# A change to a kernel

A Trainium2 kernel in raw Bass. Each change is traced through the code before it is run; then its result is given, and at the end why.

## The inputs

From the reference program:

~~~python
D_MODEL = 1024
BATCH = 1
SEQ = 1024
DEPTH = 1
SSM_WIDTH = 512
SSM_GROUP = 16
SSM_GROUPS = SSM_WIDTH // SSM_GROUP
SSM_STATE = 64
STEP_MIN = 0.001
STEP_MAX = 0.1
RET_HEADS = 4
RET_DK = 128
RET_DV = 256
RET_QK_WIDTH = RET_HEADS * RET_DK
RET_V_WIDTH = RET_HEADS * RET_DV
RET_CHUNK = 128
ROPE_BASE = 10000.0
D_FF = 4 * D_MODEL
EPS = 1e-6
IN_WIDTH = SSM_WIDTH + 2 * RET_QK_WIDTH + 2 * RET_V_WIDTH + 2 * D_MODEL
IN_SPLITS = (
    SSM_WIDTH,
    SSM_WIDTH + RET_QK_WIDTH,
    SSM_WIDTH + 2 * RET_QK_WIDTH,
    SSM_WIDTH + 2 * RET_QK_WIDTH + RET_V_WIDTH,
    SSM_WIDTH + 2 * RET_QK_WIDTH + 2 * RET_V_WIDTH,
    SSM_WIDTH + 2 * RET_QK_WIDTH + 2 * RET_V_WIDTH + D_MODEL,
)
kernel_name = "hybrid_s5_retention_gated_trunk"
_drawn_inputs = setup_inputs
def setup_inputs(seed: int = 0) -> dict:
    key = jax.random.key(seed)
    ks = jax.random.split(key, 24)
    f32 = jnp.float32
    nrm = lambda k, shape, scale: jax.random.normal(k, shape, f32) * scale
    G, P, C = SSM_GROUPS, SSM_STATE, SSM_GROUP
    x = jax.random.normal(ks[0], (BATCH, SEQ, D_MODEL), f32)
    w_in = nrm(ks[1], (DEPTH, D_MODEL, IN_WIDTH), D_MODEL ** -0.5)
    lam_re = -0.5 + nrm(ks[2], (DEPTH, G, P), 0.01)
    lam_im = math.pi * jnp.broadcast_to(jnp.arange(P, dtype=f32), (DEPTH, G, P)) + nrm(ks[3], (DEPTH, G, P), 0.01)
    b_re = nrm(ks[4], (DEPTH, G, P, C), (2.0 * C) ** -0.5)
    b_im = nrm(ks[5], (DEPTH, G, P, C), (2.0 * C) ** -0.5)
    c_re = nrm(ks[6], (DEPTH, G, C, P), (2.0 * P) ** -0.5)
    c_im = nrm(ks[7], (DEPTH, G, C, P), (2.0 * P) ** -0.5)
    d_skip = nrm(ks[8], (DEPTH, SSM_WIDTH), 1.0)
    log_step = jax.random.uniform(ks[9], (DEPTH, G), f32, math.log(STEP_MIN), math.log(STEP_MAX))
    w_glu = nrm(ks[10], (DEPTH, SSM_WIDTH, SSM_WIDTH), SSM_WIDTH ** -0.5)
    b_glu = nrm(ks[11], (DEPTH, SSM_WIDTH), 0.01)
    w_proj_ssm = nrm(ks[12], (DEPTH, SSM_WIDTH, D_MODEL), SSM_WIDTH ** -0.5)
    w_proj_ret = nrm(ks[13], (DEPTH, RET_V_WIDTH, D_MODEL), RET_V_WIDTH ** -0.5)
    w_out = nrm(ks[14], (DEPTH, D_MODEL, D_MODEL), D_MODEL ** -0.5)
    norm_mix = 1.0 + nrm(ks[15], (DEPTH, D_MODEL), 0.02)
    norm_mlp = 1.0 + nrm(ks[16], (DEPTH, D_MODEL), 0.02)
    w_up = nrm(ks[17], (DEPTH, D_MODEL, D_FF), D_MODEL ** -0.5)
    w_down = nrm(ks[18], (DEPTH, D_FF, D_MODEL), D_FF ** -0.5)
    norm_final = 1.0 + nrm(ks[19], (D_MODEL,), 0.02)
    return {"x": x, "w_in": w_in, "lam_re": lam_re, "lam_im": lam_im,
            "b_re": b_re, "b_im": b_im, "c_re": c_re, "c_im": c_im,
            "d_skip": d_skip, "log_step": log_step, "w_glu": w_glu, "b_glu": b_glu,
            "w_proj_ssm": w_proj_ssm, "w_proj_ret": w_proj_ret, "w_out": w_out,
            "norm_mix": norm_mix, "norm_mlp": norm_mlp, "w_up": w_up, "w_down": w_down,
            "norm_final": norm_final}
def setup_inputs(seed=0):
    import zlib
    import numpy as np
    out = dict(_drawn_inputs(seed))
    spreads = {}
    factors = {'lam_re': 64.0,
     'lam_im': 37.744,
     'b_re': 52.496,
     'b_im': 53.168,
     'c_re': 53.048,
     'c_im': 53.04,
     'log_step': 38.336,
     'b_glu': 45.957,
     'norm_mix': 3.938,
     'norm_mlp': 3.286,
     'norm_final': 8.182}
    for name, (base, spread) in spreads.items():
        noise = np.random.default_rng([zlib.crc32(name.encode()), seed]).standard_normal(out[name].shape)
        drawn = base * np.exp(spread * noise) if base else spread * noise
        out[name] = __import__('jax').numpy.asarray(drawn.astype(out[name].dtype))
    for name, factor in factors.items():
        out[name] = (out[name] * factor).astype(out[name].dtype)
    return out
~~~

## The kernel

This version passes the check below. Parts that the changes do not touch are left out, as marked.

~~~python
from contextlib import ExitStack
import concourse.bass as bass
from concourse import mybir
F32 = mybir.dt.float32
F32R = mybir.dt.float32r
BF16 = mybir.dt.bfloat16
I32 = mybir.dt.int32
ALU = mybir.AluOpType
ACT = mybir.ActivationFunctionType
P = 128
SEQ = 1024
D = 1024
KT = D // P
NCH = SEQ // P
HALF = 512
FF = 4096
FB = 512
N_FB = FF // FB
SSM = 512
GROUPS, STATE, CH = 32, 64, 16
T = P // CH
NT = SEQ // T
MT = SSM // P
PAIRS = GROUPS // 2
QP = PAIRS // MT
GB = 2 * QP
# ... lines 27 to 32 stand in the diff
COL_G = COL_V + HEADS * DV
COL_GATE = COL_G + HEADS * DV
LD_U, LD_GATE, LD_GLU, LD_PA, LD_RET, LD_PB, LD_OUT, LD_MLP = 0, 4, 20, 22, 26, 50, 58, 66
# ... lines 36 to 41 stand in the diff
    import math
# ... lines 43 to 56 left out
        self.eng, self.sem, self.n, self.off, self.mark = eng, sem, 0, 0, 0
    def link(self, ins):
        self.n += 1
        ins.then_inc(self.sem, 1)
        self.eng.wait_ge(self.sem, self.off + self.n)
# ... lines 62 to 67 left out
def build(nc, t):
    with ExitStack() as ctx:
        def sb(name, shape, dt=F32, where=ctx):
            return where.enter_context(nc.sbuf_tensor(name, shape, dt))
# ... lines 72 to 79 stand in the diff
        with ExitStack() as r:
            z_hi = sb("z_hi", [P, KT, SEQ], F32R, r)
            z_lo = sb("z_lo", [P, KT, SEQ], F32R, r)
        with ExitStack() as r:
            h_res = sb("h_res", [P, NCH, D], F32, r)
            hid_hi = sb("hid_hi", [P, FB // P, SEQ], F32R, r)
            hid_lo = sb("hid_lo", [P, FB // P, SEQ], F32R, r)
        ctx.enter_context(nc.sbuf_tensor("region1", [P, 2 * KT * SEQ], F32))
# ... lines 88 to 92 left out
        pwr = sb("pwr", [P, T + 1, PAIRS], F32, ph)
        pwi = sb("pwi", [P, T + 1, PAIRS], F32, ph)
        rpr = sb("rpr", [P, T, PAIRS], F32, ph)
        rpi = sb("rpi", [P, T, PAIRS], F32, ph)
        p8r = sb("p8r", [P, T, PAIRS], F32, ph)
        p8i = sb("p8i", [P, T, PAIRS], F32, ph)
        p64r = sb("p64r", [P, 4, PAIRS], F32, ph)
        p64i = sb("p64i", [P, 4, PAIRS], F32, ph)
# ... lines 101 to 106 left out
        y_raw = sb("y_raw", [P, MT, SEQ], F32, ph)
        with ExitStack() as r:
# ... lines 109 to 112 left out
            ss1 = sb("ss1", [P, NCH], F32, r)
            rs1 = sb("rs1", [P, NCH], F32, r)
# ... lines 115 to 121 stand in the diff
            toep = sb("toep", [P, GB, P], F32, r)
# ... lines 123 to 126 left out
            abt = sb("abt", [P, 2, QP, P], F32, r)
            hst = sb("hst", [P, 2, QP, NT + 1], F32, r)
            y_blk = sb("y_blk", [P, GB, NT], F32, r)
            u_back = sb("u_back", [P, SEQ], F32, r)
            ta = sb("ta", [P, SEQ], F32, r)
            tb = sb("tb", [P, SEQ], F32, r)
            gate_t = sb("gate_t", [P, 2, HALF], F32, r)
# ... lines 134 to 141 stand in the diff
            gam = sb("gam", [P, 3 * HEADS], F32, r)
# ... lines 143 to 158 left out
            yb_raw = sb("yb_raw", [P, KT, SEQ], F32, r)
# ... lines 160 to 164 left out
            rs2 = sb("rs2", [P, NCH], F32, r)
# ... lines 166 to 175 left out
        acc = ctx.enter_context(nc.psum_tensor("acc", [P, 4, HALF], F32))
        aux = ctx.enter_context(nc.psum_tensor("aux", [P, 4, HALF], F32))
        u_dram = nc.dram_tensor("u_dram", (MT, P, T, NT), F32, kind="Internal").ap()
        y_dram = nc.dram_tensor("y_dram", (MT, P, T, NT), F32, kind="Internal").ap()
        gate_dram = nc.dram_tensor("gate_dram", (2 * KT, P, SEQ), F32, kind="Internal").ap()
        ma_dram = nc.dram_tensor("ma_dram", (KT, P, SEQ), F32, kind="Internal").ap()
# ... lines 182 to 190 left out
        w_ready = sem("w_ready")
        out_ready = sem("out_ready")
        out_free = sem("out_free")
        hi_done = sem("hi_done")
        lo_done = sem("lo_done")
# ... lines 196 to 198 left out
        ss_done = sem("ss_done")
# ... lines 200 to 207 left out
        ab_turned = sem("ab_turned")
        ab_ready = sem("ab_ready")
        kern = sem("kern")
        kern_ready = sem("kern_ready")
        toep_in = sem("toep_in")
# ... lines 213 to 217 left out
        y_sent = sem("y_sent")
        y_back = sem("y_back")
        gelu_arg = sem("gelu_arg")
        gelu_sig = sem("gelu_sig")
# ... lines 222 to 229 stand in the diff
        qkt_ready = sem("qkt_ready")
# ... lines 231 to 238 left out
        yb_stored = sem("yb_stored")
# ... lines 240 to 249 left out
        squared = sem("squared")
# ... lines 251 to 256 stand in the diff
        @block.sync
        def _(sp):
            def load(n, src, k=2, waits=None):
# ... lines 260 to 325 left out
            with sp.Fori(0, N_FB) as f:
# ... lines 327 to 329 left out
                for i in range(4):
                    n = LD_MLP + 4 + i
                    load(n, w_dn[:, bass.ds(f * (FB // P) + i, 1), :], k=1, waits=(f * 8 + (n - 1), n % 2))
            sp.wait_ge(w_ready, LD_MLP + 8 * N_FB)
# ... lines 334 to 340 stand in the diff
        def _(pool):
# ... lines 342 to 384 left out
            with pool.Fori(0, N_FB) as f:
                for b in range(2):
                    for i in range(4):
# ... lines 388 to 393 stand in the diff
                nc.tensor.matmul(out, s_hi, m_hi_, start=first, stop=False)
                nc.tensor.matmul(out, s_hi, m_lo_, start=False, stop=False)
                return nc.tensor.matmul(out, s_lo, m_hi_, start=False, stop=last)
            def wait_bank(n):
                pe.wait_ge(out_free, n - 3)
# ... lines 399 to 409 left out
            def quad(n0, slot, units, a_hi, a_lo, half, w_wait, a_wait=None, hooks={}):
                for k in range(units):
# ... lines 412 to 415 left out
                    for m in range(4):
                        if k == 0 and n0 >= 4:
                            wait_bank(n0 + m)
                        mm = three(acc[:, (n0 + m) % 4, :], w_hi[:, slot, k, m * P:(m + 1) * P],
                                   w_lo[:, slot, k, m * P:(m + 1) * P], a_hi[:, k, half * HALF:(half + 1) * HALF],
# ... lines 421 to 428 stand in the diff
                    n = 2 * c + b
                    if n >= 4:
                        pe.wait_ge(z_normed, n - 3)
                    for q in range(4):
                        k = 4 * b + q
# ... lines 434 to 443 stand in the diff
                features(OUT_U + MT + m, GR_U % 2, KT, m * P, z_hi, z_lo, 1)
            pe.wait_ge(par_in, 16 * 16)
            pe.wait_ge(z_normed, 2 * NCH)
            for ri in range(2):
# ... lines 448 to 454 stand in the diff
                    slot = (GR_GATE + o // 4) % 2
                    wg = [w[:, slot, 0:4, :].rearrange("p u (a c) -> p (u a) c", a=2) for w in (w_hi, w_lo)]
                    cs = slice(d % 2 * P, (d % 2 + 1) * P)
                    pe.wait_ge(out_free, b * 8 + (n - 3))
                    for k in range(KT):
                        if o % 4 == 0 and k % 4 == 0:
                            pe.wait_ge(w_ready, b * 4 + (LD_GATE + o // 4 * 2 + k // 4 + 1))
                        mm = three(acc[:, n % 4, :], wg[0][:, k, cs], wg[1][:, k, cs],
                                   z_hi[:, k, half * HALF:(half + 1) * HALF],
                                   z_lo[:, k, half * HALF:(half + 1) * HALF], k == 0, k == KT - 1)
                    mm.then_inc(out_ready, 1)
# ... lines 466 to 493 left out
                def outputs():
# ... lines 495 to 504 left out
                                              hst[rows, 1, q, 0:NT], start=False, stop=True)
# ... lines 506 to 522 stand in the diff
            for j in range(2):
# ... lines 524 to 543 left out
            def qkv_part(h, c, k):
# ... lines 545 to 547 left out
                if c == 0 and k % 2 == 0:
                    pe.wait_ge(w_ready, h * 6 + (LD_RET + 2 + k // 2 + 1))
                mm = three(acc[:, n % 4, :], z_hi[:, k, c * P:(c + 1) * P], z_lo[:, k, c * P:(c + 1) * P],
# ... lines 551 to 556 stand in the diff
                def turn_qk(c):
# ... lines 558 to 583 left out
                for s in range(NCH + 3):
                    for k in range(KT):
                        if s < NCH:
                            qkv_part(h, s, k)
                        elif more:
# ... lines 589 to 594 stand in the diff
                            attend(s - 2)
# ... lines 596 to 599 left out
                if more:
# ... lines 601 to 606 stand in the diff
            with pe.Fori(0, HEADS - 1) as h:
                head(h, True)
            head(HEADS - 1, False)
            for j in range(2):
# ... lines 611 to 621 stand in the diff
                                       w_lo[:, slot, k, d * P:(d + 1) * P], z_hi[:, k, half * HALF:(half + 1) * HALF],
                                       z_lo[:, k, half * HALF:(half + 1) * HALF], k == 0, k == KT - 1)
                        mm.then_inc(out_ready, 1)
            def turn_z2(c):
                pe.wait_ge(diag2_made, c + 1)
                for b in range(2):
                    n = 2 * c + b
                    if n >= 4:
                        pe.wait_ge(z2_normed, n - 3)
                    for q in range(4):
                        k = 4 * b + q
                        mm = nc.tensor.matmul(aux[:, n % 4, q * P:(q + 1) * P], h_res[:, c, k * P:(k + 1) * P],
                                              diag2[:], start=True, stop=True)
                    mm.then_inc(z2_turned, 1)
            for j in range(2):
                for c in range(NCH):
# ... lines 638 to 640 left out
                    for k in range(KT):
                        if n == OUT_OUT:
                            pe.wait_ge(lo_done, SP_M + 2 * k + 2)
                        if c == 0 and k % 2 == 0:
# ... lines 645 to 660 stand in the diff
                        for k in range(KT):
                            if half == 0 and q == 0 and k % 2 == 0:
                                pe.wait_ge(w_ready, f * 8 + (LD_MLP + k // 2 + 1))
# ... lines 664 to 667 left out
                for j in range(2):
                    for c in range(NCH):
# ... lines 670 to 674 left out
                        for q in range(FB // P):
                            if j == 0 and c == 0:
                                pe.wait_ge(w_ready, f * 8 + (LD_MLP + 4 + q + 1))
                            mm = three(acc[:, n % 4, :], hid_hi[:, q, c * P:(c + 1) * P],
# ... lines 679 to 684 stand in the diff
                nc.scalar.activation(dst, src, ACT.Copy).then_inc(hi_done, 1)
            def square_x(c):
                act.wait_ge(x_ready[c], 16)
                if c >= 1:
                    act.wait_ge(ss_done, c)
                nc.scalar.activation(x_junk[:], x_in[:, c, :], ACT.Square, accum_out=ss1[:, c:c + 1])\
                  .then_inc(ss_done, 1)
            for c in range(4):
                square_x(c)
            for c in range(NCH):
                for b in range(2):
                    n = 2 * c + b
# ... lines 697 to 705 stand in the diff
# ... lines 706 to 720 left out
            def load_u(b):
                for j in range(T):
# ... lines 723 to 729 stand in the diff
                    if o >= 2:
                        act.wait_ge(gate_sent[o % 2], b * 64 + 16 * (o // 2))
                    nc.scalar.activation(gate_t[:, o % 2, :], acc[:, o % 4, :], ACT.Sigmoid).then_inc(out_free, 1)
                    act.wait_ge(out_free, b * 8 + (OUT_GATE + o + 1))
                    act.dma_start(gate_dram[bass.ds(b * 4 + d, 1), :, half * HALF:(half + 1) * HALF]
                                  .rearrange("a p s -> p (a s)"), gate_t[:, o % 2, :]).then_inc(gate_sent[o % 2], 16)
                def store_y():
                    act.wait_ge(y_prod, b + 1)
                    nc.scalar.activation(y_blk[:].rearrange("p (q e) s -> p e q s", e=2),
                                         aux[:, 2:4, :].rearrange("p e (q s) -> p e q s", q=QP), ACT.Copy)\
                      .then_inc(y_copied, 1)
                    act.wait_ge(y_copied, b + 1)
# ... lines 742 to 785 stand in the diff
                for m in range(MT):
                    n = half * MT + m
                    act.wait_ge(out_ready, OUT_GLU + n + 1)
# ... lines 789 to 800 left out
# ... lines 801 to 817 stand in the diff
                n = OUT_RET + c
                act.wait_ge(out_ready, h * 16 + (n + 1))
                act.wait_ge(out_free, h * 16 + (n - 1))
                nc.scalar.activation(sig_t[:, c % 2, :], acc[:, n % 4, 0:DV], ACT.Sigmoid).then_inc(sig_g, 1)
            def head(h, more):
# ... lines 823 to 843 left out
                def take_qkt(c):
# ... lines 845 to 850 stand in the diff
# ... lines 851 to 853 left out
                    if 2 <= s <= NCH + 1:
# ... lines 855 to 876 stand in the diff
# ... lines 877 to 911 left out
            def mlp_block(f):
                act.wait_ge(out_free, f * 24 + OUT_MLP)
                for n in range(8):
                    half, q = n // 4, n % 4
                    act.wait_ge(out_ready, f * 24 + (OUT_MLP + n + 1))
                    act.wait_ge(lo_done, f * 8 + (SP_HID + n - 1))
                    nc.scalar.activation(relu[:, n % 2, :], acc[:, n % 4, :], ACT.Relu).then_inc(out_free, 1)
                    if n >= 1:
                        hidden_hi(f, n - 1)
                hidden_hi(f, 7)
# ... lines 922 to 928 left out
            for c in range(NCH):
                act.wait_ge(out_free, OUT_MLP + 24 * (N_FB - 1) + 16 + c + 1)
                if c >= 1:
# ... lines 932 to 937 stand in the diff
            link = ch.link
            V = nc.vector
            def lo_split(dst, src, hi):
                V.tensor_tensor(dst, src, hi.bitcast(F32), ALU.subtract).then_inc(lo_done, 1)
            def rstd(dst, a, width):
# ... lines 943 to 948 left out
                for step in range(3):
                    if w == 1:
                        link(V.scalar_tensor_tensor(out=y2, in0=y, scalar=m, in1=y, op0=ALU.mult, op1=ALU.mult))
                    else:
                        link(V.tensor_tensor(y2, y, y, ALU.mult))
# ... lines 954 to 962 stand in the diff
                for b in range(2):
                    n = 2 * c + b
                    dve.wait_ge(z_turned, n + 1)
                    if n >= 4:
                        dve.wait_ge(lo_done, SP_Z + n - 3)
                    V.tensor_tensor(z_tmp[:, n % 4, :].rearrange("p (k s) -> p k s", k=4),
                                    aux[:, n % 4, :].rearrange("p (k s) -> p k s", k=4),
                                    nmix[:, 4 * b:4 * b + 4].unsqueeze(2).broadcast_to([P, 4, P]), ALU.mult)\
                     .then_inc(z_normed, 1)
            def lo_z(c):
                for b in range(2):
                    n = 2 * c + b
                    dve.wait_ge(hi_done, SP_Z + n + 1)
                    lo_split(z_lo[:, 4 * b:4 * b + 4, c * P:(c + 1) * P],
# ... lines 977 to 995 stand in the diff
                if name not in slot_of:
                    slot_of[name] = len(slot_of)
                return coef[:, slot_of[name], :]
# ... lines 999 to 1003 left out
            def tt(dst, a, b, op):
                link(V.tensor_tensor(dst, a, b, op))
# ... lines 1006 to 1072 left out
            step, mag, ang = cf("step"), cf("mag"), cf("ang")
# ... lines 1074 to 1079 stand in the diff
            link(V.memset(pwr[:, 0, :], 1.0))
# ... lines 1081 to 1102 left out
            tt(bbr[:], bbr[:], bbi[:], ALU.subtract)
# ... lines 1104 to 1131 stand in the diff
            def prepare(b):
# ... lines 1133 to 1156 left out
            def scan(b):
# ... lines 1158 to 1163 left out
                def mac(dst, ar, ai, x, shape, n, last=False):
# ... lines 1165 to 1174 left out
                    ins = V.tensor_tensor(dst, dst, t1, ALU.add)
# ... lines 1176 to 1222 left out
            for half in range(2):
# ... lines 1224 to 1229 left out
                for m in range(MT):
                    n = half * MT + m
# ... lines 1232 to 1240 stand in the diff
                dve.wait_ge(sig_g, h * 8 + (c + 1))
                V.tensor_tensor(silu_g[:, c, :], acc[:, n % 4, 0:DV], sig_t[:, c % 2, :], ALU.mult)\
                 .then_inc(out_free, 1)
            def head(h, more):
                def cnt(c):
                    return h * 8 + (c + 1)
                def rotate(c):
# ... lines 1248 to 1253 left out
                    for a, dst in ((0, rot[:, 0, :, :]),
                                   (1, kvk[:, c % 2, :].rearrange("p (b d) -> p b d", b=2))):
                        V.tensor_tensor(dst[:, 0, :], rc[:, a, 0, :], rsn[:, a, 1, :], ALU.subtract)
                        ins = V.tensor_tensor(dst[:, 1, :], rsn[:, a, 0, :], rc[:, a, 1, :], ALU.add)
# ... lines 1258 to 1262 left out
                def norm_o(c):
# ... lines 1264 to 1270 left out
                    rstd(ors[:, 0:1], oss[:, c % 2:c % 2 + 1], DV)
# ... lines 1272 to 1277 stand in the diff
                    if s >= 2:
# ... lines 1279 to 1291 stand in the diff
                ch.enter(h, PER_HEAD)
# ... lines 1293 to 1301 stand in the diff
                hs = slice(half * HALF, (half + 1) * HALF)
                dve.wait_ge(out_ready, OUT_PB + n + 1)
# ... lines 1304 to 1342 left out
            def mlp_block(f, last):
# ... lines 1344 to 1352 left out
                for j in range(2):
                    for c in range(NCH):
                        n = OUT_MLP + 8 + 8 * j + c
                        dve.wait_ge(out_ready, f * 24 + (n + 1))
# ... lines 1357 to 1363 stand in the diff
                rstd(rs2[:, 2 * p:2 * p + 2], ss2[:, 2 * p:2 * p + 2], D)
# ... lines 1365 to 1372 stand in the diff
            last_norm(NCH // 2 - 1)
# ... lines 1374 to 1399 left out
~~~

## The check

Each version is built for the chip and then run in the instruction-level simulator with its race detector on. The run must end, and the outputs must be finite and agree with the reference within bounds. A version can fail by a data race, a semaphore race, a deadlock, NaN or inf, wrong values, a read of memory that it has not written, or a refusal by the build. The simulator fills memory that was never written with NaN and refuses most reads of bytes that still belong to an earlier tile. The race detector takes semaphore waits and drains, with what follows from them, as order. Queue order serves between TensorE's matmuls and transposes, except in the row-tile case below; on another engine it does not order a compute instruction's write after an earlier compute instruction's read, whatever the distance. It also counts as data races, when nothing orders them, two engines on one PSUM bank and 32-partition quadrant, reads included; two matmuls from different row tiles of one tiling mode into one bank and quadrant; and two Pool instructions in which different Q7 cores both read or both write the same 16 partitions, the cores being counted from each operand's start partition. A wait on an engine's compute instruction covers its earlier compute instructions. Most reads of SBUF or PSUM bytes last written under another tensor's name are refused, padding included.

## Change 1, to the kernel above

~~~diff
--- before.py
+++ after.py
@@ -27,6 +27,7 @@
 SUP = NT // T
 HEADS, DK, DV = 4, 128, 256
 EPS = 1e-6
+GA = MT + 2
 COL_Q = SSM
 COL_K = COL_Q + HEADS * DK
 COL_V = COL_K + HEADS * DK
@@ -36,6 +37,7 @@
 GR_U, GR_GATE, GR_GLU, GR_PA, GR_RET, GR_PB, GR_OUT, GR_MLP = 0, 1, 5, 6, 8, 16, 18, 20
 OUT_U, OUT_GATE, OUT_GLU, OUT_PA, OUT_RET, OUT_PB, OUT_OUT, OUT_MLP = 0, 8, 40, 48, 64, 128, 144, 160
 SP_Z, SP_Y, SP_YA, SP_YB, SP_M, SP_Z2, SP_HID = 0, 16, 20, 28, 36, 52, 68
+STEPS_FIRST, STEPS_MID, STEPS_LAST = (2, 3, 7), (1, 2, 6), (0, 1, 5)
 LN2 = (0.693359375, -2.12194440e-4)
 MAGIC = 12582912.0
 def parts(value, n):
@@ -72,8 +74,8 @@
         def sem(name):
             return ctx.enter_context(nc.semaphore(name))
         ident = sb("ident", [P, P])
-        rs_bits = sb("rs_bits", [P, 2], I32)
-        rs_tmp = sb("rs_tmp", [P, 4, 2])
+        rs_bits = sb("rs_bits", [P, 4], I32)
+        rs_tmp = sb("rs_tmp", [P, 4, 4])
         stage = sb("stage", [P, 2, 2 * HALF])
         w_hi = sb("w_hi", [P, 2, KT, HALF], F32R)
         w_lo = sb("w_lo", [P, 2, KT, HALF], F32R)
@@ -115,7 +117,7 @@
             nmix = sb("nmix", [P, KT], F32, r)
             c_raw = sb("c_raw", [P, 2, MT, P], F32, r)
             b_raw = sb("b_raw", [P, 2, PAIRS, CH], F32, r)
-            coef = sb("coef", [P, 40, PAIRS], F32, r)
+            coef = sb("coef", [P, 56, PAIRS], F32, r)
             ibits = sb("ibits", [P, 2, PAIRS], I32, r)
         with ExitStack() as r:
             u_blk = sb("u_blk", [P, GB, NT], F32, r)
@@ -134,8 +136,8 @@
         with ExitStack() as r:
             y_hl = sb("y_hl", [P, MT, 2, SEQ], F32R, r)
             y_hi, y_lo = y_hl[:, :, 0, :], y_hl[:, :, 1, :]
-            glu_s = sb("glu_s", [P, MT, HALF], F32, r)
-            ga_t = sb("ga_t", [P, 2, HALF], F32, r)
+            ga_t = sb("ga_t", [P, GA, HALF], F32, r)
+            glu_s = ga_t[:, 0:MT, :]
         ph.close()
         with ExitStack() as r:
             rope = sb("rope", [P, NCH, P], F32, r)
@@ -222,8 +224,8 @@
         y_done = sem("y_done")
         gate_sent = [sem(f"gate_sent{i}") for i in range(2)]
         glu_sig = sem("glu_sig")
-        ga_in = [sem(f"ga_in{i}") for i in range(2)]
-        ma_sent = [sem(f"ma_sent{i}") for i in range(2)]
+        ga_in = [sem(f"ga_in{i}") for i in range(GA)]
+        ma_sent = [sem(f"ma_sent{i}") for i in range(GA)]
         sig_g = sem("sig_g")
         rotated = sem("rotated")
         qk_turned = sem("qk_turned")
@@ -251,6 +253,8 @@
         nf_in = sem("nf_in")
         f_ss = sem("f_ss")
         f_done = sem("f_done")
+        f_scaled = sem("f_scaled")
+        f_done_pool = sem("f_done_pool")
         stored = sem("stored")
         nf = stage[:, 0, :]
         block = ctx.enter_context(nc.Block())
@@ -334,7 +338,10 @@
             nfin = t["norm_final"]
             sp.dma_start(nf, bass.AP(tensor=nfin.tensor, offset=0, ap=[[0, P], [1, D]])).then_inc(nf_in, 16)
             for c in range(NCH):
-                sp.wait_ge(f_done, c + 1)
+                if c % 2 == 0 or c == NCH - 1:
+                    sp.wait_ge(f_done, (c + 1) // 2 + 1)
+                else:
+                    sp.wait_ge(f_done_pool, c // 2 + 1)
                 sp.dma_start(out_rows[:, c, :], h_res[:, c, :]).then_inc(stored, 16)
             sp.wait_ge(stored, 16 * NCH)
         @block.gpsimd
@@ -388,6 +395,11 @@
                         n = LD_MLP + 4 * b + i
                         split(raw[n % 2], f * 64 + 16 * (g_slot + (n - LD_PB) // 2 + 1), n % 2, (GR_MLP + b) % 2,
                               2 * i, f * 8 + (n + 1), freed=f * 24 + (OUT_MLP - 8 + 8 * b) if i == 0 else None)
+            pool.wait_ge(nf_in, 16)
+            for p in range(NCH // 2 - 1):
+                c = 2 * p + 1
+                pool.wait_ge(f_scaled, p + 1)
+                nc.gpsimd.tensor_tensor(h_res[:, c, :], h_res[:, c, :], nf, ALU.mult).then_inc(f_done_pool, 1)
         @block.tensor
         def _(pe):
             def three(out, s_hi, s_lo, m_hi_, m_lo_, first, last):
@@ -421,8 +433,8 @@
                                    a_lo[:, k, half * HALF:(half + 1) * HALF], k == 0, k == units - 1)
                         if k == units - 1:
                             mm.then_inc(out_ready, 1)
-                    if k in hooks:
-                        turn_x(hooks[k])
+                    for c in hooks.get(k, ()):
+                        turn_x(c)
             def turn_x(c):
                 pe.wait_ge(diag_made, c + 1)
                 for b in range(2):
@@ -434,10 +446,10 @@
                         mm = nc.tensor.matmul(aux[:, n % 4, q * P:(q + 1) * P], x_in[:, c, k * P:(k + 1) * P],
                                               diag1[:, c % 2, :], start=True, stop=True)
                     mm.then_inc(z_turned, 1)
-            for c in range(5):
+            for c in range(4):
                 turn_x(c)
             pe.wait_ge(lo_done, SP_Z + 8)
-            quad(OUT_U, GR_U % 2, KT, z_hi, z_lo, 0, LD_U + 1, hooks={1: 5, 2: 6, 4: 7})
+            quad(OUT_U, GR_U % 2, KT, z_hi, z_lo, 0, LD_U + 1, hooks={1: (4, 5), 3: (6, 7)})
             for m in range(MT):
                 if m == 0:
                     pe.wait_ge(lo_done, SP_Z + 16)
@@ -448,7 +460,7 @@
                 for m in range(MT):
                     mm = nc.tensor.transpose(aux[:, ri, m * P:(m + 1) * P], c_raw[:, ri, m, :], ident[:])
             mm.then_inc(ct_turned, 1)
-            def batch(b, last):
+            def batch(b, steps):
                 def gate(o):
                     d, half = o // 2, o % 2
                     n = OUT_GATE + o
@@ -506,17 +518,18 @@
                     mm.then_inc(y_prod, 1)
                 for o in range(8):
                     gate(o)
-                    if o == 0:
+                    if o == steps[0]:
                         turn_ab()
-                    if o == 1:
+                    if o == steps[1]:
                         add_state()
                         impulse()
-                    if o == (5 if last else 6):
+                    if o == steps[2]:
                         outputs()
             pe.wait_ge(ct_ready, 1)
-            with pe.Fori(0, MT - 1) as b:
-                batch(b, False)
-            batch(MT - 1, True)
+            batch(0, STEPS_FIRST)
+            with pe.Fori(1, MT - 1) as b:
+                batch(b, STEPS_MID)
+            batch(MT - 1, STEPS_LAST)
             quad(OUT_GLU, GR_GLU % 2, MT, y_hi, y_lo, 0, LD_GLU + 1, a_wait=SP_Y + 1)
             for m in range(MT):
                 features(OUT_GLU + MT + m, GR_GLU % 2, MT, m * P, y_hi, y_lo, 1)
@@ -551,6 +564,20 @@
                            w_hi[:, sq, k, :], w_lo[:, sq, k, :], k == 0, k == KT - 1)
                 if k == KT - 1:
                     mm.then_inc(out_ready, 1)
+            def pb_quad(k):
+                slot = GR_PB % 2
+                pe.wait_ge(lo_done, SP_YB + k + 1)
+                if k % 2 == 0:
+                    pe.wait_ge(w_ready, LD_PB + k // 2 + 1)
+                for o in range(4):
+                    d, half = o // 2, o % 2
+                    if k == 0:
+                        wait_bank(OUT_PB + o)
+                    mm = three(acc[:, (OUT_PB + o) % 4, :], w_hi[:, slot, k, d * P:(d + 1) * P],
+                               w_lo[:, slot, k, d * P:(d + 1) * P], z_hi[:, k, half * HALF:(half + 1) * HALF],
+                               z_lo[:, k, half * HALF:(half + 1) * HALF], k == 0, k == KT - 1)
+                    if k == KT - 1:
+                        mm.then_inc(out_ready, 1)
             def head(h, more):
                 def cnt(c):
                     return h * 8 + (c + 1)
@@ -589,6 +616,8 @@
                             for i in (2 * k, 2 * k + 1):
                                 c = 2 * (s - NCH) + i // KT
                                 g_part(h + 1, c, i % KT)
+                        elif k in (1, 4, 6) and s < NCH + 2:
+                            pb_quad(3 * (s - NCH) + (1, 4, 6).index(k))
                         if k == 0 and s >= 3:
                             turn_yb(s - 3)
                         if k == 1 and 2 <= s <= NCH + 1:
@@ -601,6 +630,9 @@
                     for c in (6, 7):
                         for k in range(KT):
                             g_part(h + 1, c, k)
+                else:
+                    pb_quad(6)
+                    pb_quad(7)
             for c in range(NCH):
                 for k in range(KT):
                     g_part(0, c, k)
@@ -611,11 +643,11 @@
                 for d in range(4):
                     for half in range(2):
                         n = OUT_PB + 8 * j + 2 * d + half
+                        if n < OUT_PB + 4:
+                            continue
                         slot = (GR_PB + j) % 2
                         wait_bank(n)
                         for k in range(KT):
-                            if n == OUT_PB:
-                                pe.wait_ge(lo_done, SP_YB + k + 1)
                             if d == 0 and half == 0 and k % 2 == 0:
                                 pe.wait_ge(w_ready, LD_PB + 4 * j + k // 2 + 1)
                             mm = three(acc[:, n % 4, :], w_hi[:, slot, k, d * P:(d + 1) * P],
@@ -645,16 +677,17 @@
                             pe.wait_ge(w_ready, LD_OUT + 4 * j + k // 2 + 1)
                         mm = three(acc[:, n % 4, :], m_hi[:, k, c * P:(c + 1) * P], m_lo[:, k, c * P:(c + 1) * P],
                                    w_hi[:, slot, k, :], w_lo[:, slot, k, :], k == 0, k == KT - 1)
-                        if j == 1 and c >= 1 and k == 5:
-                            turn_z2(c - 1)
                     mm.then_inc(out_ready, 1)
-            turn_z2(NCH - 1)
-            with pe.Fori(0, N_FB) as f:
+                    if j == 1 and c >= 1:
+                        turn_z2(c - 1)
+            def mlp_block(f, first):
                 pe.wait_ge(lo_done, SP_Z2 + 8)
                 for half in range(2):
                     for q in range(FB // P):
                         n = OUT_MLP + 4 * half + q
                         slot = GR_MLP % 2
+                        if first and n == OUT_MLP + 1:
+                            turn_z2(NCH - 1)
                         if half == 1 and q == 0:
                             pe.wait_ge(lo_done, SP_Z2 + 16)
                         pe.wait_ge(out_free, f * 24 + (n - 3))
@@ -679,6 +712,9 @@
                                        hid_lo[:, q, c * P:(c + 1) * P], w_hi[:, slot, 2 * q + j, :],
                                        w_lo[:, slot, 2 * q + j, :], q == 0, q == FB // P - 1)
                         mm.then_inc(out_ready, 1)
+            mlp_block(0, True)
+            with pe.Fori(1, N_FB) as f:
+                mlp_block(f, False)
         @block.scalar
         def _(act):
             def hi_split(dst, src):
@@ -697,9 +733,8 @@
                     act.wait_ge(z_normed, n + 1)
                     hi_split(z_hi[:, 4 * b:4 * b + 4, c * P:(c + 1) * P],
                              z_tmp[:, n % 4, :].rearrange("p (k s) -> p k s", k=4))
-                if c in (0, 2):
+                if c < 4:
                     square_x(c + 4)
-                    square_x(c + 5)
             for n in range(8):
                 half, m = n // MT, n % MT
                 act.wait_ge(out_ready, OUT_U + n + 1)
@@ -723,7 +758,7 @@
                     act.dma_start(u_blk[j * CH:(j + 1) * CH, :, :],
                                   u_dram[bass.ds(b, 1), :, j, :].rearrange("a (g c) n -> (a c) g n", c=CH))\
                        .then_inc(u_blk_in, 16)
-            def batch(b, last):
+            def batch(b, steps):
                 def gate(o):
                     d, half = o // 2, o % 2
                     act.wait_ge(out_ready, b * 8 + (OUT_GATE + o + 1))
@@ -742,44 +777,42 @@
                     for j in range(T):
                         act.dma_start(y_dram[bass.ds(b, 1), :, j, :].rearrange("a (g c) n -> (a c) g n", c=CH),
                                       y_blk[j * CH:(j + 1) * CH, :, :]).then_inc(y_sent, 16)
-                gate(0)
-                act.wait_ge(ab_turned, b + 1)
-                nc.scalar.activation(abt[:].rearrange("p r q s -> p r (q s)"), aux[:, 0:2, :], ACT.Copy)\
-                  .then_inc(ab_ready, 1)
-                gate(1)
-                act.wait_ge(kern, b + 1)
-                nc.scalar.activation(toep[0:CH, :, :].rearrange("p (b g) s -> p b (g s)", b=2),
-                                     aux[0:CH, 2:4, :], ACT.Copy).then_inc(kern_ready, 1)
-                act.wait_ge(kern_ready, b + 1)
-                for j in range(1, T):
-                    act.dma_start(toep[j * CH:(j + 1) * CH, :, j * CH:P], toep[0:CH, :, 0:P - j * CH])\
-                       .then_inc(toep_in, 16)
-                for o in range(2, 6):
+                    act.dma_start(u_back[:], u_dram[bass.ds(b, 1)].rearrange("a p j n -> (a p) (j n)"))\
+                       .then_inc(y_back, 16)
+                for o in range(8):
                     gate(o)
-                if last:
-                    store_y()
-                    act.wait_ge(y_done, MT - 1)
-                    for m in range(MT - 1):
-                        hi_split(y_hi[:, m, :], y_raw[:, m, :])
-                    gate(6)
-                else:
-                    gate(6)
-                    store_y()
-                    load_u(b + 1)
-                act.wait_ge(y_sent, b * 128 + 128)
-                act.dma_start(y_blk[:].rearrange("p g s -> p (g s)"),
-                              y_dram[bass.ds(b, 1)].rearrange("a p j n -> (a p) (j n)")).then_inc(y_back, 16)
-                act.dma_start(u_back[:], u_dram[bass.ds(b, 1)].rearrange("a p j n -> (a p) (j n)"))\
-                   .then_inc(y_back, 16)
-                gate(7)
+                    if o == steps[0]:
+                        act.wait_ge(ab_turned, b + 1)
+                        nc.scalar.activation(abt[:].rearrange("p r q s -> p r (q s)"), aux[:, 0:2, :], ACT.Copy)\
+                          .then_inc(ab_ready, 1)
+                    if o == steps[1]:
+                        act.wait_ge(kern, b + 1)
+                        nc.scalar.activation(toep[0:CH, :, :].rearrange("p (b g) s -> p b (g s)", b=2),
+                                             aux[0:CH, 2:4, :], ACT.Copy).then_inc(kern_ready, 1)
+                        act.wait_ge(kern_ready, b + 1)
+                        for j in range(1, T):
+                            act.dma_start(toep[j * CH:(j + 1) * CH, :, j * CH:P], toep[0:CH, :, 0:P - j * CH])\
+                               .then_inc(toep_in, 16)
+                    if o == steps[2]:
+                        store_y()
+                        if steps is STEPS_LAST:
+                            act.wait_ge(y_done, MT - 1)
+                            for m in range(MT - 1):
+                                hi_split(y_hi[:, m, :], y_raw[:, m, :])
+                        act.wait_ge(y_sent, b * 128 + 128)
+                        act.dma_start(y_blk[:].rearrange("p g s -> p (g s)"),
+                                      y_dram[bass.ds(b, 1)].rearrange("a p j n -> (a p) (j n)")).then_inc(y_back, 16)
+                        if steps is not STEPS_LAST:
+                            load_u(b + 1)
                 for s in range(2):
                     act.wait_ge(gate_sent[s], b * 64 + 64)
                 act.wait_ge(gelu_arg, b + 1)
                 nc.scalar.activation(tb[:], ta[:], ACT.Sigmoid, scale=1.5957691216057308).then_inc(gelu_sig, 1)
             load_u(0)
-            with act.Fori(0, MT - 1) as b:
-                batch(b, False)
-            batch(MT - 1, True)
+            batch(0, STEPS_FIRST)
+            with act.Fori(1, MT - 1) as b:
+                batch(b, STEPS_MID)
+            batch(MT - 1, STEPS_LAST)
             act.wait_ge(y_done, MT)
             hi_split(y_hi[:, MT - 1, :], y_raw[:, MT - 1, :])
             for half in range(2):
@@ -801,17 +834,22 @@
             order = [(j, half, d) for j in range(2) for half in range(2) for d in range(4)]
             def load_ga(n):
                 j, half, d = order[n]
-                act.dma_start(ga_t[:, n % 2, :], gate_dram[4 * j + d, :, half * HALF:(half + 1) * HALF])\
-                   .then_inc(ga_in[n % 2], 16)
+                i = (n + MT) % GA
+                act.dma_start(ga_t[:, i, :], gate_dram[4 * j + d, :, half * HALF:(half + 1) * HALF])\
+                   .then_inc(ga_in[i], 16)
             load_ga(0)
             load_ga(1)
+            act.wait_ge(out_free, OUT_GLU + 8)
+            for n in range(2, GA):
+                load_ga(n)
             for n, (j, half, d) in enumerate(order):
+                i = (n + MT) % GA
                 act.wait_ge(out_free, OUT_PA + n + 1)
-                act.dma_start(ma_dram[4 * j + d, :, half * HALF:(half + 1) * HALF], ga_t[:, n % 2, :])\
-                   .then_inc(ma_sent[n % 2], 16)
-                if n + 2 < len(order):
-                    act.wait_ge(ma_sent[n % 2], 16 * (n // 2 + 1))
-                    load_ga(n + 2)
+                act.dma_start(ma_dram[4 * j + d, :, half * HALF:(half + 1) * HALF], ga_t[:, i, :])\
+                   .then_inc(ma_sent[i], 16)
+                if n >= 2 and n - 2 + GA < len(order):
+                    act.wait_ge(ma_sent[(n - 2 + MT) % GA], 16 * ((n - 2) // GA + 1))
+                    load_ga(n - 2 + GA)
             act.wait_ge(lo_done, SP_YA + 8)
             act.wait_ge(ret_in, 48)
             def g_sigmoid(h, c):
@@ -845,6 +883,8 @@
                     act.wait_ge(qk_turned, cnt(c))
                     nc.scalar.activation(qkt[:].rearrange("p a s -> p (a s)"), aux[:, 0, 0:2 * P], ACT.Copy)\
                       .then_inc(qkt_ready, 1)
+                def hi_yb(k):
+                    hi_split(z_hi[:, k, :], yb_raw[:, k, :])
                 act.wait_ge(out_free, h * 16 + (OUT_RET + NCH))
                 for s in range(1, NCH + 4):
                     if s <= NCH:
@@ -855,22 +895,26 @@
                         square_o(s - 2)
                     if more and s >= NCH and s < NCH + 3:
                         g_sigmoid(h + 1, 2 * (s - NCH))
+                    if s == NCH and not more:
+                        act.wait_ge(out_ready, OUT_PB)
+                        hi_yb(0)
                     if s <= NCH:
                         take_qkt(s - 1)
+                    if s >= NCH and not more:
+                        for k in ((1, 2), (3, 4, 5), (6, 7), ())[s - NCH]:
+                            if k == 6:
+                                act.wait_ge(yb_stored, NCH * HEADS)
+                            hi_yb(k)
                     if more and s >= NCH:
                         for c in ((2 * (s - NCH) + 1,) if s < NCH + 3 else (6, 7)):
                             g_sigmoid(h + 1, c)
             for c in range(NCH):
                 g_sigmoid(0, c)
-            for s in range(2):
-                act.wait_ge(ma_sent[s], 16 * len(order) // 2)
+            for i in range(GA):
+                act.wait_ge(ma_sent[i], 16 * len([n for n in range(len(order)) if (n + MT) % GA == i]))
             with act.Fori(0, HEADS - 1) as h:
                 head(h, True)
             head(HEADS - 1, False)
-            act.wait_ge(out_ready, OUT_PB)
-            act.wait_ge(yb_stored, NCH * HEADS)
-            for k in range(KT):
-                hi_split(z_hi[:, k, :], yb_raw[:, k, :])
             act.wait_ge(lo_done, SP_YB + KT)
             act.dma_start(nmlp[:], t["norm_mlp"].rearrange("a (k p) -> p (a k)", p=P), allow_slow_non_contiguous=True).then_inc(nmlp_in, 16)
             def block_of(n):
@@ -932,6 +976,10 @@
                     act.wait_ge(f_ss, c)
                 nc.scalar.activation(h_junk[:], h_res[:, c, :], ACT.Square, accum_out=ss2[:, c:c + 1])\
                   .then_inc(f_ss, 1)
+                if c % 2 == 0 and c >= 2:
+                    act.wait_ge(f_done, c // 2)
+                    nc.scalar.activation(h_res[:, c - 1, :], h_res[:, c - 1, :], ACT.Copy, scale=rs2[:, c - 1:c])\
+                      .then_inc(f_scaled, 1)
         @block.vector
         def _(dve):
             ch = Chain(dve, chain_v)
@@ -954,9 +1002,9 @@
                         link(V.tensor_tensor(y2, y2, m, ALU.mult))
                     link(V.scalar_tensor_tensor(out=dst if step == 2 else y, in0=y2, scalar=1.5, in1=y,
                                                 op0=ALU.add, op1=ALU.mult))
-            def rstd_x(p):
-                dve.wait_ge(ss_done, 2 * p + 2)
-                rstd(rs1[:, 2 * p:2 * p + 2], ss1[:, 2 * p:2 * p + 2], D)
+            def rstd_x(c, n):
+                dve.wait_ge(ss_done, c + n)
+                rstd(rs1[:, c:c + n], ss1[:, c:c + n], D)
             def diag_x(c):
                 V.tensor_scalar(diag1[:, c % 2, :], ident[:], rs1[:, c:c + 1], None, ALU.mult).then_inc(diag_made, 1)
             def norm_z(c):
@@ -977,19 +1025,20 @@
                              z_tmp[:, n % 4, :].rearrange("p (k s) -> p k s", k=4),
                              z_hi[:, 4 * b:4 * b + 4, c * P:(c + 1) * P])
             dve.wait_ge(const_in, 32)
-            rstd_x(0)
+            rstd_x(0, 2)
             diag_x(0)
             diag_x(1)
-            rstd_x(1)
-            for c in range(NCH):
+            rstd_x(2, 2)
+            for c in range(4):
                 norm_z(c)
-                if c + 2 < NCH:
+                if c < 2:
                     diag_x(c + 2)
-                if c in (1, 3):
-                    rstd_x((c + 3) // 2)
                 if c >= 1:
                     lo_z(c - 1)
-            lo_z(NCH - 1)
+            lo_z(3)
+            rstd_x(4, 4)
+            diag_x(4)
+            diag_x(5)
             dve.wait_ge(par_in, 16 * 16)
             slot_of = {"lr": 0, "li": 1, "ls": 2}
             def cf(name):
@@ -1074,6 +1123,13 @@
             exp(step, cf("ls"))
             tt(ang, lr, step, ALU.mult)
             exp(mag, ang)
+            for c in range(4, NCH):
+                norm_z(c)
+                if c < 6:
+                    diag_x(c + 2)
+                if c >= 5:
+                    lo_z(c - 1)
+            lo_z(NCH - 1)
             tt(ang, li, step, ALU.mult)
             sn, cs = cf("sn"), cf("cs")
             sincos(sn, cs, ang)
@@ -1104,28 +1160,36 @@
             tt(bbi[:], br, wide(ki), ALU.mult)
             tt(bi, bi, wide(kr), ALU.mult)
             tt(bbi[:], bbi[:], bi, ALU.add)
-            def cmul(dr, di, ar, ai, xr, xi):
-                t1, t2, t3, t4 = cf("m1"), cf("m2"), cf("m3"), cf("m4")
-                V.tensor_tensor(t1, ar, xr, ALU.mult)
-                V.tensor_tensor(t2, ai, xi, ALU.mult)
-                V.tensor_tensor(t3, ar, xi, ALU.mult)
-                tt(t4, ai, xr, ALU.mult)
-                V.tensor_tensor(dr, t1, t2, ALU.subtract)
-                tt(di, t3, t4, ALU.add)
-            for k in range(2, T + 1):
-                cmul(pwr[:, k, :], pwi[:, k, :], pwr[:, k - 1, :], pwi[:, k - 1, :], pwr[:, 1, :], pwi[:, 1, :])
+            def powers(pr, pi, i0, count):
+                n = 1
+                while n < count:
+                    src, dst, top = slice(i0, i0 + n), slice(i0 + n, i0 + 2 * n), slice(i0 + n - 1, i0 + n)
+                    t1, t2, t3, t4 = [coef[:, 40 + 4 * i:40 + 4 * i + n, :] for i in range(4)]
+                    xr, xi = [p[:, top, :].broadcast_to([P, n, PAIRS]) for p in (pr, pi)]
+                    V.tensor_tensor(t1, pr[:, src, :], xr, ALU.mult)
+                    V.tensor_tensor(t2, pi[:, src, :], xi, ALU.mult)
+                    V.tensor_tensor(t3, pr[:, src, :], xi, ALU.mult)
+                    link(V.tensor_tensor(t4, pi[:, src, :], xr, ALU.mult))
+                    V.tensor_tensor(pr[:, dst, :], t1, t2, ALU.subtract)
+                    link(V.tensor_tensor(pi[:, dst, :], t3, t4, ALU.add))
+                    n *= 2
+            powers(pwr, pwi, 1, T)
             for k in range(T):
                 V.tensor_copy(rpr[:, k, :], pwr[:, T - 1 - k, :])
                 V.tensor_copy(rpi[:, k, :], pwi[:, T - 1 - k, :])
             V.tensor_copy(p8r[:, 0, :], pwr[:, T, :])
             link(V.tensor_copy(p8i[:, 0, :], pwi[:, T, :]))
-            for k in range(1, T):
-                cmul(p8r[:, k, :], p8i[:, k, :], p8r[:, k - 1, :], p8i[:, k - 1, :], p8r[:, 0, :], p8i[:, 0, :])
+            powers(p8r, p8i, 0, T)
             V.tensor_copy(p64r[:, 0, :], p8r[:, T - 1, :])
             link(V.tensor_copy(p64i[:, 0, :], p8i[:, T - 1, :]))
             for k in range(1, 4):
-                cmul(p64r[:, k, :], p64i[:, k, :], p64r[:, k - 1, :], p64i[:, k - 1, :],
-                     p64r[:, k - 1, :], p64i[:, k - 1, :])
+                t1, t2, t3 = [coef[:, 40 + 4 * i, :] for i in range(3)]
+                xr, xi = p64r[:, k - 1, :], p64i[:, k - 1, :]
+                V.tensor_tensor(t1, xr, xr, ALU.mult)
+                V.tensor_tensor(t2, xi, xi, ALU.mult)
+                link(V.tensor_tensor(t3, xr, xi, ALU.mult))
+                V.tensor_tensor(p64r[:, k, :], t1, t2, ALU.subtract)
+                link(V.tensor_tensor(p64i[:, k, :], t3, t3, ALU.add))
             dve.wait_ge(ct_ready, 1)
             link(V.memset(toep[:].rearrange("p g s -> p (g s)"), 0.0))
             link(V.memset(hst[:, :, :, 0:1], 0.0))
@@ -1232,9 +1296,10 @@
                     dve.wait_ge(hi_done, SP_YA + n + 1)
                     lo_split(y_lo[:, m, hs], y_raw[:, m, hs], y_hi[:, m, hs])
             for n in range(16):
+                i = (n + MT) % GA
                 dve.wait_ge(out_ready, OUT_PA + n + 1)
-                dve.wait_ge(ga_in[n % 2], 16 * (n // 2 + 1))
-                V.tensor_tensor(ga_t[:, n % 2, :], acc[:, n % 4, :], ga_t[:, n % 2, :], ALU.mult).then_inc(out_free, 1)
+                dve.wait_ge(ga_in[i], 16 * (n // GA + 1))
+                V.tensor_tensor(ga_t[:, i, :], acc[:, n % 4, :], ga_t[:, i, :], ALU.mult).then_inc(out_free, 1)
             dve.wait_ge(ret_in, 48)
             def g_silu(h, c):
                 n = OUT_RET + c
@@ -1272,6 +1337,9 @@
                     V.scalar_tensor_tensor(out=yb[:], in0=aux[:, 2, 0:DV], scalar=ors[:, 0:1], in1=silu_g[:, c, :],
                                            op0=ALU.mult, op1=ALU.mult).then_inc(yb_ready, 1)
                     dve.wait_ge(yb_ready, cnt(c))
+                def lo_yb(k):
+                    dve.wait_ge(hi_done, SP_YB + k + 1)
+                    lo_split(z_lo[:, k, :], yb_raw[:, k, :], z_hi[:, k, :])
                 for s in range(1, NCH + 2):
                     if s <= NCH:
                         rotate(s - 1)
@@ -1279,13 +1347,21 @@
                         norm_o(s - 2)
                     if more and s >= NCH:
                         g_silu(h + 1, 2 * (s - NCH))
+                    if s == NCH and not more:
+                        lo_yb(0)
                     if s <= NCH:
                         decay(s - 1)
                     if more and s >= NCH:
                         g_silu(h + 1, 2 * (s - NCH) + 1)
+                    if s == NCH and not more:
+                        lo_yb(1)
+                        lo_yb(2)
                 if more:
                     for c in range(4, NCH):
                         g_silu(h + 1, c)
+                else:
+                    for k in range(3, KT):
+                        lo_yb(k)
             for c in range(NCH):
                 g_silu(0, c)
             with dve.Fori(0, HEADS - 1) as h:
@@ -1293,9 +1369,6 @@
                 head(h, True)
                 ch.leave(HEADS - 1)
             head(HEADS - 1, False)
-            for k in range(KT):
-                dve.wait_ge(hi_done, SP_YB + k + 1)
-                lo_split(z_lo[:, k, :], yb_raw[:, k, :], z_hi[:, k, :])
             dve.wait_ge(out_free, OUT_PB)
             for n in range(16):
                 d, half = n // 2, n % 2
@@ -1357,7 +1430,7 @@
                         hs = slice(j * HALF, (j + 1) * HALF)
                         V.tensor_tensor(h_res[:, c, hs], h_res[:, c, hs], acc[:, n % 4, :], ALU.add)\
                          .then_inc(out_free, 1)
-                        if last and j == 1 and c % 2 == 1 and c >= 3:
+                        if last and j == 1 and c % 2 == 0 and c >= 2:
                             last_norm(c // 2 - 1)
             def last_norm(p):
                 dve.wait_ge(f_ss, 2 * p + 2)
@@ -1365,8 +1438,9 @@
                 if p == 0:
                     dve.wait_ge(nf_in, 16)
                 for c in (2 * p, 2 * p + 1):
-                    V.scalar_tensor_tensor(out=h_res[:, c, :], in0=h_res[:, c, :], scalar=rs2[:, c:c + 1], in1=nf,
-                                           op0=ALU.mult, op1=ALU.mult).then_inc(f_done, 1)
+                    if c % 2 == 0 or c == NCH - 1:
+                        V.scalar_tensor_tensor(out=h_res[:, c, :], in0=h_res[:, c, :], scalar=rs2[:, c:c + 1], in1=nf,
+                                               op0=ALU.mult, op1=ALU.mult).then_inc(f_done, 1)
             with dve.Fori(0, N_FB - 1) as f:
                 mlp_block(f, False)
             mlp_block(N_FB - 1, True)
~~~

### Trace

1. The diff, hunk by hunk.
   - Constants: `GA = 6`, and `STEPS_*` tuples for hook positions.
   - `rs_bits` and `rs_tmp` become 4 wide. `coef` goes from 40 to 56 slots.
   - `ga_t` gets 6 slots, `glu_s` aliases slots 0..3, and `ga_in`/`ma_sent` become six semaphores each. `f_scaled` and `f_done_pool` are new.
   - SP: the final store waits on `f_done` or `f_done_pool`. Pool: the norm multiply of odd chunks 1, 3, 5.
   - PE: turn_x hooks; `batch(b, steps)`, first trip peeled; `pb_quad` in the last head; the first four PB outputs skipped later; turn_z2 moved; `mlp_block` peeled.
   - ACT: `square_x` order, batch order, six-slot `ga_t` ring, `hi_yb` inside the last head, scaling of odd chunks.
   - DVE: the second half of the z work comes after `exp(mag, ang)`; `powers`; ga ring; `lo_yb` inside the last head; last norm shared out.

2. Front end. DVE makes diags 0..3, runs `norm_z(0..3)`, `lo_z(3)`, then `rstd_x(4, 4)`, which waits `ss_done` 8. ACT issues `square_x(c + 4)` after the hi splits of c = 0..3, which need `z_normed` up to 8, already produced. PE waits `lo_done` 8 before the quad, then `turn_x(4)` needs `diag_made` 5, made before the parameter work. Does `diag_x(4)` overwrite slot 0 under turn_x(2)? `norm_z(2)` waited `z_turned` 6, so no. `norm_z(6)` at n=12 needs `lo_done` 9, from `lo_z(4)` in trip c=5. Closed, given that the `par_in` loads, which are left out, do not stand behind this work.

3. `powers(pwr, pwi, 1, 8)`: n=1 writes index 2 from 1·1; n=2 writes 3..4 from 1..2 times 2; n=4 writes 5..8 from 1..4 times 4. The exponents match, and index 8 is the last of 9. For p8 the trips write 1, 2..3, 4..7, also right. The temporaries end at 40+12+4 = 56, the new size. Each product group ends in a `link`, which covers the earlier ones. p64: `t1 - t2` and `t3 + t3` are the square. Closed.

4. Batch order. First trip on PE: gates 0, 1, 2, turn_ab, gate 3, add_state and impulse, gates 4..7, outputs. ACT runs gates 0..2, the abt copy, gate 3, the toep copy, gates 4..7, then store_y: the same sequence. Trips 1..2 and 3 match likewise. `u_back` is now loaded in `store_y`, after `y_prod` of this batch and after the previous trip's `gelu_arg` wait. Nothing printed shows a cycle.

5. ga ring. n=0,1 use slots 4,5; n=2..5 use 0..3, loaded after `out_free` OUT_GLU+8. At n=2 ACT waits `ma_sent[4]` 16 and loads n=6 into slot 4. At n=11 it waits `ma_sent[(9+4)%6=1]` 16·2 and loads 15 into slot 1. DVE waits 16·(n//6+1): n=15 waits 48 on slot 1, fed by n=3, 9, 15. The final waits are 48 or 32 by slot. Closed; the DVE reads of `glu_s` precede ACT's last y splits only by left-out lines.

6. The last head, PE. `for s in range(NCH + 3)`, `for k in range(KT)`: with `more` false and s=8, k=0 issues `turn_yb(5)`. At k=1 the `elif k in (1, 4, 6) and s < NCH + 2` arm runs first and calls `pb_quad(3*0 + 0) = pb_quad(0)`. Only below it stands `if k == 1 and 2 <= s <= NCH + 1:` with `attend(s - 2)`, that is `attend(6)`.
   `pb_quad(0)` begins with `pe.wait_ge(lo_done, SP_YB + k + 1)`, which is 28+1 = 29.

7. Who lifts `lo_done` to 29? The YA splits end at SP_YA + 8 = 28. The 29th increment is `lo_yb(0)` on DVE. In the last head DVE's trip s=8 is `rotate(7)`, `norm_o(6)`, then `if s == NCH and not more: lo_yb(0)`. `norm_o(6)` reads `aux[:, 2, 0:DV]` and `oss[:, 0:1]`, the output and square sum of chunk 6.

8. Could chunk 6's output exist before `attend(6)`? DVE's `decay(s - 1)` at s=7 handles chunk 6, and PE's `attend(s - 2)` at s=8 uses it. The index s-2 is the same in `attend`, `square_o` and `norm_o`. The bodies of `attend` and `square_o` are left out, but `turn_yb`, the qk turn, `qkv_part`, `g_part` and `pb_quad` are the other printed PE jobs of the head and none of them produces o. So `norm_o(6)` needs `attend(6)`.

9. Does ACT offer a way round? `lo_yb(0)` also waits `hi_done` SP_YB+1, from `hi_yb(0)`. ACT's trip s=8 runs `square_o(6)` before `act.wait_ge(out_ready, OUT_PB)` and `hi_yb(0)`. The square of chunk 6 again needs `attend(6)`. So both helper engines stand behind `attend(6)`, and PE stands at `lo_done` ≥ 29 in front of it. The Trainium skill's PSUM page says TensorE matmuls start and complete in program order, so `attend(6)` cannot pass the wait. The cycle is closed: PE waits for DVE `lo_yb(0)`, behind `norm_o(6)`, behind PE `attend(6)`.

10. Do earlier heads escape? With `more` true that arm is `g_part`, which waits on no `lo_done` from this head, so heads 0..2 run through.

11. Remaining places. ACT `hi_yb(6)` waits `yb_stored` 32 at s=10; where the last yb store is issued is left out. The tail: `last_norm(p)` runs at c=2, 4, 6 and waits `f_ss` 2p+2; ACT has squared chunks 0..2p+1 by then. ACT waits `f_done` c//2, scales chunk c-1, and Pool multiplies it by `nf` in SBUF. SP's counts are c=0:1, 2:2, 4:3, 6:4, 7:5, and five DVE increments exist. `turn_z2(7)` after MLP output 0 serves half 1 only, since `SP_Z2 + 8` covers chunks 0..3. Closed.

12. Weighing. The only fault that follows from printed lines is the wait in `pb_quad(0)` placed ahead of `attend(6)`. It holds on every schedule, since all three queues are in order, and it is met before the tail. No race found comes earlier. The forecast is a hang in the last retention head at s=8.

Verdict before the run: it deadlocks (chance of passing: 6 in 100).

### Result

The version deadlocked.

~~~text
DeadlockException: Deadlock detected!
simulate(): machine quiescent with 23 timeline(s) still parked — deadlock:
  core 0 I-261: parked on SemWait { wait: SyncWait { sync_type: semaphore, id: 116, ant_name: Some("w_ready"), wait_mode: sem_ge_imm, wait_value: Some(59), wait_reg: None }, receive_overhead_ns: 0 }
  core 0 I-3281: parked on SemWait { wait: SyncWait { sync_type: semaphore, id: 120, ant_name: Some("lo_done"), wait_mode: sem_ge_imm, wait_value: Some(29), wait_reg: None }, receive_overhead_ns: 12 }
  core 0 I-570: parked on SemWait { wait: SyncWait { sync_type: semaphore, id: 117, ant_name: Some("out_ready"), wait_mode: sem_ge_imm, wait_value: Some(136), wait_reg: None }, receive_overhead_ns: 8 }
  core 0 I-6068: parked on SemWait { wait: SyncWait { sync_type: semaphore, id: 171, ant_name: Some("o_ready"), wait_mode: sem_ge_imm, wait_value: Some(31), wait_reg: None }, receive_overhead_ns: 8 }
  core 0 I-8245: parked on SemWait { wait: SyncWait { sync_type: semaphore, id: 171, ant_name: Some("o_ready"), wait_mode: sem_ge_imm, wait_value: Some(31), wait_reg: None }, receive_overhead_ns: 7 }
[cut]
~~~

## Trying a fix

Steps 6 to 9 found it: `lo_done` 29 is `pb_quad(0)`; the two `o_ready` 31 waits (3·8+7) are, likely, DVE's and ACT's for `attend(6)`. The cut message adds `w_ready` 59 and `out_ready` 136, likely followers. Trip 9 repeats the slip with `attend(7)`.

~~~diff
--- before.py
+++ after.py
@@ -617,6 +617,4 @@
                                 c = 2 * (s - NCH) + i // KT
                                 g_part(h + 1, c, i % KT)
-                        elif k in (1, 4, 6) and s < NCH + 2:
-                            pb_quad(3 * (s - NCH) + (1, 4, 6).index(k))
                         if k == 0 and s >= 3:
                             turn_yb(s - 3)
@@ -627,4 +625,7 @@
                         if k == 6 and 1 <= s <= NCH:
                             score(s - 1)
+                    if not more and NCH <= s < NCH + 2:
+                        for i in range(3):
+                            pb_quad(3 * (s - NCH) + i)
                 if more:
                     for c in (6, 7):
~~~

Each trip's three `pb_quad` calls now follow all of its attention work, so `attend(6)` precedes the wait for 29 and `attend(7)` those for 32 to 34. `lo_yb(1)` stands behind `decay(7)`, whose scores are likely issued in trip 8. The order of the eight accumulations stays. Still open are the `yb_stored` 32 wait at ACT's s=10, which needs the last store before it, and the tail, which has not yet run. Chance of passing: 69 in 100.

The patched version passed the check.

The run confirms that both trips end and that the bounds hold; it was not made on a chip. The patch cures the fault: every wait keeps its value, and only the place of six `pb_quad` calls changes. Given up is their interleaving with the attention steps inside trips 8 and 9. That the scores of chunk 7 are issued in trip 8 is shown by the patch's context lines `if k == 6 and 1 <= s <= NCH:` and `score(s - 1)`; that `decay(7)` waits for them rests on left-out lines. The check asked for no other printed place to be mended.

## Why change 1 failed

A wait that an engine meets in order before an instruction on which the wait's own producers depend never ends. The rule follows from the code's queues and waits. A chip would hang too, as the waits are real semaphores and the Trainium skill has matmuls start in program order.

Before the change, the PE met the `SP_YB` waits only in the projection loop after the last head, and ACT and DVE made those splits after their own last head. All attention work had then been issued.

The trace in hindsight. The forecast of the trace was right. Steps 6 to 9 decided it and hold. Step 8 took the role of `attend` from matching indices, its body being left out. Step 12 called the wait in `pb_quad(0)` the only fault that follows from printed lines. That is too narrow: in trip 9 `pb_quad(3)` stood ahead of `attend(7)`, with `lo_yb(3)` behind `norm_o(7)`. The patch's context shows one more such place: in trip 8 `pb_quad(1)` at `k == 4` and `pb_quad(2)` at `k == 6` stood ahead of `score(7)`, with `lo_yb(1)` and `lo_yb(2)` behind `decay(7)`, if `decay(7)` needs those scores. Step 5 left the `glu_s` order, and step 11 the issue of the last yb store, to left-out lines; the patched version keeps both printed pieces and passes, which settles them for the simulator.

To carry over. When work of a later stage is woven into a pipelined loop on an in-order engine, check at each insertion point that its wait's producers need nothing this engine issues after that point, in the same trip or a later one.
